# A change to a kernel

A Trainium2 kernel in Tile. Each change is traced through the code before it is run; then its result is given, and at the end why.

## The inputs

From the reference program:

~~~python
D_MODEL = 1024
BATCH = 1
SEQ = 512
DEPTH = 2
N_A_LAYERS = DEPTH // 2
N_B_LAYERS = DEPTH - N_A_LAYERS
CONV_WIDTH = 3
D_FF = 2816
N_HEADS = 8
QK_NOPE_DIM = 128
QK_ROPE_DIM = 64
V_HEAD_DIM = 128
Q_LORA_RANK = 512
KV_LORA_RANK = 256
ROPE_THETA = 10000.0
RMS_EPS = 1e-6
Q_BLOCK = 128
kernel_name = "yoco_shortconv_mla_convffn_trunk"
_drawn_inputs = setup_inputs
def setup_inputs(seed: int = 0) -> dict:
    key = jax.random.key(seed)
    ks = jax.random.split(key, 24)
    f32 = jnp.float32
    def w(k, shape, fan_in):
        return jax.random.normal(k, shape, f32) * (fan_in ** -0.5)
    def gain(k, shape):
        return 1.0 + 0.02 * jax.random.normal(k, shape, f32)
    return {
        "x": jax.random.normal(ks[0], (BATCH, SEQ, D_MODEL), f32),
        "a_mix_norm": gain(ks[1], (N_A_LAYERS, D_MODEL)),
        "a_w_in": w(ks[2], (N_A_LAYERS, D_MODEL, 3 * D_MODEL), D_MODEL),
        "a_conv": w(ks[3], (N_A_LAYERS, CONV_WIDTH, D_MODEL), CONV_WIDTH),
        "a_w_out": w(ks[4], (N_A_LAYERS, D_MODEL, D_MODEL), D_MODEL),
        "b_mix_norm": gain(ks[5], (N_B_LAYERS, D_MODEL)),
        "b_w_dq": w(ks[6], (N_B_LAYERS, D_MODEL, Q_LORA_RANK), D_MODEL),
        "b_q_norm": gain(ks[7], (N_B_LAYERS, Q_LORA_RANK)),
        "b_w_uq": w(ks[8], (N_B_LAYERS, Q_LORA_RANK, N_HEADS * (QK_NOPE_DIM + QK_ROPE_DIM)), Q_LORA_RANK),
        "b_w_o": w(ks[9], (N_B_LAYERS, N_HEADS * V_HEAD_DIM, D_MODEL), N_HEADS * V_HEAD_DIM),
        "kv_in_norm": gain(ks[10], (D_MODEL,)),
        "w_dkv": w(ks[11], (D_MODEL, KV_LORA_RANK + QK_ROPE_DIM), D_MODEL),
        "kv_norm": gain(ks[12], (KV_LORA_RANK,)),
        "w_ukv": w(ks[13], (KV_LORA_RANK, N_HEADS * (QK_NOPE_DIM + V_HEAD_DIM)), KV_LORA_RANK),
        "ffn_norm": gain(ks[14], (DEPTH, D_MODEL)),
        "ffn_w_up": w(ks[15], (DEPTH, D_MODEL, 2 * D_FF), D_MODEL),
        "ffn_conv": w(ks[16], (DEPTH, CONV_WIDTH, 2 * D_FF), CONV_WIDTH),
        "ffn_w_down": w(ks[17], (DEPTH, D_FF, D_MODEL), D_FF),
        "final_norm": gain(ks[18], (D_MODEL,)),
    }
def setup_inputs(seed=0):
    import zlib
    import numpy as np
    out = dict(_drawn_inputs(seed))
    spreads = {}
    factors = {'b_mix_norm': 8.0,
     'b_q_norm': 8.0,
     'kv_in_norm': 8.0,
     'kv_norm': 8.0,
     'ffn_norm': 3.442,
     'final_norm': 2.9}
    for name, (base, spread) in spreads.items():
        noise = np.random.default_rng([zlib.crc32(name.encode()), seed]).standard_normal(out[name].shape)
        drawn = base * np.exp(spread * noise) if base else spread * noise
        out[name] = __import__('jax').numpy.asarray(drawn.astype(out[name].dtype))
    for name, factor in factors.items():
        out[name] = (out[name] * factor).astype(out[name].dtype)
    return out
~~~

## The kernel

This version passes the check below.

~~~python
from contextlib import ExitStack
import numpy as np
import concourse.bass as bass
import concourse.tile as tile
from concourse import mybir
from concourse.masks import make_identity
from concourse._compat import with_exitstack
F32 = mybir.dt.float32
F32R = mybir.dt.float32r
AF = mybir.ActivationFunctionType
ALU = mybir.AluOpType
AX = mybir.AxisListType
P = 128
T = 512
D = 1024
KD = D // P
Q = T // 2
DFF = 2816
NFF = DFF // P
PARTS = [(0, 4), (4, 8), (8, 12), (12, 16), (16, 22)]
HID = 8
FFN = [[("p", 0), ("p", 1), ("Q", 2)], [("p", 0), ("p", 1), ("p", 2), ("p", 3)]]
for _l in range(2):
    FFN[_l] += [("Q", 4 + 2 * _i, _i // 2, 4 * (_i % 2), 4 * (_i % 2) + 4) for _i in range(6)]
    FFN[_l] += [("Q", 16, 3, 0, 2), ("Q", 18, 3, 2, 4), ("p", 20), ("p", 21), ("D", 3, 4, 8)]
FFN[0] += [("E", 4)]
FFN[1] += [("R", 0), ("R", 1), ("E", 4)]
NH = 8
EPS = 1e-6
SCALE = 192 ** -0.5
CB = 8
NEG = -3.0e38
G_MIX, G_FFN, G_KV, G_B, G_Q, G_C = 0, 8, 24, 32, 40, 44
C_A = 46
C_F = C_A + 24
NV = C_F + 2 * 3 * 2 * NFF
ORDER = [("v", 0), ("v", 1), ("r", 0), ("p", 0), ("p", 1)]
for _h in range(NH):
    ORDER += [("s", _h)] + ([("a", _h - 1)] if _h else [("r", 1), ("t", 0)])
    if _h < 6:
        ORDER += [("p", _h + 2)]
    elif _h == 6:
        ORDER += [("w", 1, 4, 8)]
    else:
        ORDER += [("w", 2, 4, 6)]
    ORDER += [("t", _h)] if _h else []
    ORDER += {3: [("w", 0, 0, 4)], 4: [("w", 0, 4, 8)], 5: [("w", 1, 0, 4)], 6: [("w", 2, 0, 4)],
              7: [("w", 2, 6, 8)]}.get(_h, [])
ORDER += [("a", 7), ("w", 3, 0, 8)]
def slots(layer):
    out = []
    for what, *a in FFN[layer]:
        if what == "Q":
            out += [(p, a[0]) for p in ("P1", "P2", "P6", "P5", "P7")]
            if len(a) > 1:
                out.append(("D", *a[1:]))
            out += [("P4", a[0]), ("P3", a[0])]
        else:
            out.append((what, *a))
    return out
MIX = {2: [0, "P1", "P2", "P6", "P5", "P7", 1, "P4", "P3"], 6: ["P1", "P2", "P6", "P5", "P7", 0, "P4", "P3", 1]}
MIX[4] = MIX[2]
PROD = {"P1": ("W11", "B", True, 0), "P2": ("W12", "A", True, 2), "P6": ("S2", "B", False, 6),
        "P5": ("S1", "C", True, 4), "P7": ("S3", "B", False, 5), "P4": ("W22", "B", False, 7),
        "P3": ("S4", "C", False, 3)}
class Plan:
    def __init__(self):
        self.kinds, self.loads, self.part = [], [], []
    def plain(self, blocks):
        for b in blocks:
            self.part.append(b)
            if len(self.part) == CB:
                self.kinds.append(("plain", []))
                self.loads.append(self.part)
                self.part = []
    def cols(self, name, m, ks):
        self.plain((name, k, m) for k in ks)
    def prod(self, p, name, *cols):
        assert not self.part
        kind = PROD[p][0]
        new = {"W11": ["11", "21", "22"], "W12": ["12"]}.get(kind, [])
        self.kinds.append((kind, new))
        for r in new:
            row, half = int(r[0]) - 1, int(r[1]) - 1
            self.loads.append([(name, 2 * i + half, cols[row] + s) for s in range(2) for i in range(KD // 2)])
def plan():
    p = Plan()
    for k in range(KD):
        for t in (1, 2, 0):
            p.cols("win", t * KD, [k])
    for t in (1, 2, 0):
        p.cols("win", t * KD + 1, range(KD))
    for m in range(2, KD, 2):
        for what in MIX[m]:
            if what in (0, 1):
                p.cols("win", m + what, range(KD))
            else:
                p.prod(what, "win", KD + m, 2 * KD + m)
    for m in range(KD):
        p.cols("wout", m, range(KD))
    def ffn(layer):
        for what, j, *h in slots(layer):
            if what == "p":
                p.cols(f"up{layer}", j, range(KD))
                p.cols(f"up{layer}", NFF + j, range(KD))
            elif what == "D" or what == "E" and layer == 0:
                for m in range(*(h or (0, KD))):
                    p.cols(f"dn{layer}", m, range(*PARTS[j]))
            elif what == "E":
                for half in range(2):
                    for k in range(*PARTS[j]):
                        p.plain(("dn1", k, 4 * half + c) for c in range(4))
            elif what != "R":
                p.prod(what, f"up{layer}", j, NFF + j)
    ffn(0)
    for k in range(KD):
        p.plain(("wd", k, m) for m in range(3))
    for m in range(4):
        p.cols("wq", m, range(KD))
    for what, n, *ms in ORDER:
        if what == "v":
            for k in range(2):
                p.plain(("wv", k, m) for m in range(4 * n, 4 * n + 4))
        elif what == "r":
            for m in range(2):
                p.cols("rope", 2 * n + m, range(4))
        elif what == "p":
            p.cols("wk", n, range(2))
            p.cols("qn", n, range(4))
        elif what == "w":
            for m in range(*ms):
                p.cols("wo", m, (2 * n, 2 * n + 1))
    ffn(1)
    assert not p.part
    return p
class Weights:
    def __init__(self, nc, pool, src):
        self.nc, self.pool, self.src = nc, pool, src
        self.kinds = plan().kinds
        self.n = len(self.kinds)
        self.raw, self.ready, self.done, self.pos = 0, [], 0, 0
        self.first, self.group, self.extra = [], {}, None
    def tile(self, tag, d, pool=None, bufs=3):
        return (pool or self.pool).tile([P, CB * P], d, tag=tag, name=f"{tag}{self.raw}_{len(self.ready)}", bufs=bufs)
    def load(self, t, a=0, z=CB):
        s = slice(a * P, z * P)
        self.nc.sync.dma_start(t[:, s], self.src[self.raw][:, s])
        if z == CB:
            self.raw += 1
        return t
    def raw_tile(self):
        return self.tile("wraw", F32)
    def spare(self, role):
        return self.tile("x" + role, F32, self.extra, 1)
    def split(self, raw, a=0, z=CB):
        if a == 0:
            pool, n = (self.extra, 1) if self.extra and len(self.ready) % 4 == 3 else (self.pool, 3)
            self.ready.append(tuple(self.tile(t, F32R, pool, n) for t in ("whi", "wlo")))
        hi, lo = (t[:, a * P:z * P] for t in self.ready[-1])
        raw = raw[:, a * P:z * P]
        self.nc.scalar.activation(hi, raw, AF.Copy)
        self.nc.vector.tensor_tensor(lo, raw, hi, op=ALU.subtract)
    def prepare(self):
        c = len(self.ready)
        (kind, new), g = self.kinds[c], self.group
        for r in new:
            g[r] = self.load(self.raw_tile() if r == "11" else self.spare(r))
        if kind == "plain":
            raw = self.first.pop(0) if self.first else self.load(self.raw_tile())
        elif kind == "W11":
            g["s3"] = self.spare("s3")
            self.add(g["s3"], g["11"], g["21"])
            raw = g["11"]
        elif kind == "S2":
            g["s2"] = self.spare("s2")
            self.add(g["s2"], g["s3"], g["22"])
            raw = g["s2"]
        elif kind == "S1":
            raw = g["21"]
            self.add_to(raw, g["22"])
        elif kind == "S3":
            raw = g["s3"]
        elif kind == "S4":
            raw = g["s2"]
            self.add_to(raw, g["12"])
        else:
            raw = g[kind[1:]]
        self.split(raw)
    def add(self, o, a, b):
        self.nc.vector.tensor_tensor(o, a, b, op=ALU.add)
    def add_to(self, a, b):
        self.nc.gpsimd.dma_start(a, b, accum_op=ALU.add)
    def ahead(self):
        while len(self.ready) < min(self.n, self.done + (4 if self.extra else 3)):
            self.prepare()
    def take(self, n=1):
        o = self.pos
        assert o + n <= CB and self.kinds[self.done][0] == "plain"
        self.ahead()
        hi, lo = self.ready[self.done]
        self.pos += n
        if self.pos == CB:
            self.pos, self.done = 0, self.done + 1
        return hi[:, o * P:(o + n) * P], lo[:, o * P:(o + n) * P]
    def chunk(self, kind):
        assert self.pos == 0 and self.kinds[self.done][0] == kind
        self.ahead()
        self.done += 1
        return self.ready[self.done - 1]
@with_exitstack
def trunk(ctx: ExitStack, tc: tile.TileContext, xT, wst, pvec, tabs, sign, gfin, out):
    nc = tc.nc
    V, S, G, PE = nc.vector, nc.scalar, nc.gpsimd, nc.tensor
    def open_(name, side):
        p = tc.tile_pool(name=name, bufs=1, side=side, reuse_waits="tile")
        return p, p.__enter__()
    def close(p):
        p[0].__exit__(None, None, None)
    cp = ctx.enter_context(tc.tile_pool(name="cp", bufs=1, side="left"))
    wp = ctx.enter_context(tc.tile_pool(name="wp", bufs=1, side="left"))
    ap_ = ctx.enter_context(tc.tile_pool(name="ap", bufs=1, side="left"))
    pp = ctx.enter_context(tc.tile_pool(name="pp", bufs=4, space=bass.MemoryType.PSUM))
    def pad(pool, n):
        pool.tile([P, n // 4], F32, name=nm("pad"), bufs=1)
    uid = [0]
    def nm(s):
        uid[0] += 1
        return f"{s}_{uid[0]}"
    turn_ = [0]
    def bank(tag=None):
        if tag is None:
            turn_[0] ^= 1
            tag = f"p{turn_[0]}"
        return pp.tile([P, T], F32, tag=tag, name=nm("ps"), bufs=4)
    W = Weights(nc, wp, wst)
    pad(ctx.enter_context(tc.tile_pool(name="rp", bufs=1, side="right")), 32)
    pad(ap_, 32)
    sg = ap_.tile([P, 1], F32, name="sg")
    ss = [ap_.tile([P, 8], F32, name=f"ss{tb}") for tb in range(4)]
    pv = cp.tile([P, NV], F32, name="pv")
    G.dma_start(pv[:, :G_FFN], pvec[:, :G_FFN])
    ident = cp.tile([P, P], F32, name="ident")
    make_identity(nc, ident)
    ones_f = cp.tile([P, P], F32, name="ones_f")
    nc.gpsimd.memset(ones_f, 1.0)
    ones = cp.tile([P, P], F32R, name="ones")
    V.tensor_copy(ones, ones_f)
    S.activation(ones_f, ones_f, AF.Copy)
    def col(c):
        return pv[:, c:c + 1]
    def mm3(ps, w, a, start, stop):
        (wh, wl), (ah, al, *halves) = w, a
        if halves:
            for b in range(2):
                o, p, q = (t[:, b * Q:b * Q + Q] for t in (ps, ah, al))
                PE.matmul(o, wh, p, start=start and b == 0, stop=False, skip_group_check=True)
                PE.matmul(o, wh, q, start=False, stop=False, skip_group_check=True)
                PE.matmul(o, wl, p, start=False, stop=stop, skip_group_check=True)
            return
        PE.matmul(ps, wh, ah, start=start, stop=False)
        PE.matmul(ps, wh, al, start=False, stop=False)
        PE.matmul(ps, wl, ah, start=False, stop=stop)
    def gemm(slabs, mid=None, tag=None):
        ps = bank(tag)
        n = len(slabs)
        for i, a in enumerate(slabs):
            if mid and i == n // 2:
                mid()
            mm3(ps, W.take(), a, i == 0, i == n - 1)
        return ps
    def pair(pool, tag, bufs):
        return (pool.tile([P, T], F32R, tag=tag + "H", name=nm(tag + "H"), bufs=bufs),
                pool.tile([P, T], F32R, tag=tag + "L", name=nm(tag + "L"), bufs=bufs))
    def split(pool, tag, bufs, src, gain=None):
        hi, lo = pair(pool, tag, bufs)
        if gain is None:
            S.activation(hi, src, AF.Copy)
            V.tensor_tensor(lo, src, hi, op=ALU.subtract)
        else:
            S.activation(hi, src, AF.Copy, scale=gain)
            V.scalar_tensor_tensor(lo, src, gain, hi, op0=ALU.mult, op1=ALU.subtract)
        return hi, lo
    def spread2(ps, parts):
        for b in range(2):
            for i, d in enumerate(parts):
                o, d = (t[:, b * Q:b * Q + Q] for t in (ps, d))
                PE.matmul(o, ones, d, start=i == 0 and b == 0, stop=i == 1, skip_group_check=True)
    padded = []
    def hidden(pool, n, src):
        o = split(pool, "hid", n, src)
        if pool not in padded:
            padded.append(pool)
            pad(pool, 320)
        return *o, True
    class Norm:
        def __init__(self):
            self.acc = ap_.tile([P, T], F32, tag="acc", name=nm("acc"), bufs=1)
            self.n = 0
        def add(self, src):
            if self.n == 0:
                S.activation(self.acc, src, AF.Square)
            else:
                sq = ap_.tile([P, T], F32, tag="sq", name=nm("sq"), bufs=2)
                S.activation(sq, src, AF.Square)
                V.tensor_tensor(self.acc, self.acc, sq, op=ALU.add)
            self.n += 1
        def sums(self, tag=None):
            hi, lo = (ap_.tile([P, T], F32R, tag="sq", name=nm("na"), bufs=2) for _ in range(2))
            S.activation(hi, self.acc, AF.Copy)
            V.tensor_tensor(lo, self.acc, hi, op=ALU.subtract)
            ps = bank(tag)
            spread2(ps, (hi, lo))
            c = ap_.tile([P, 16], F32, tag="nc", name=nm("nc"), bufs=2)
            d = ap_.tile([P, T], F32, tag="sq", name=nm("nd"), bufs=2)
            for b in range(4):
                bs = slice(b * P, b * P + P)
                V.tensor_tensor_reduce(out=d[:, bs], in0=ps[:, bs], in1=ident, scale=1.0, scalar=0.0,
                                       op0=ALU.mult, op1=ALU.add, accum_out=c[:, b:b + 1])
            v, t, r, e = (c[:, 4 * i:4 * i + 4] for i in range(4))
            V.tensor_scalar(v, v, 1.0 / (self.n * P), EPS, op0=ALU.mult, op1=ALU.add)
            S.activation(t, v, AF.Sqrt)
            V.reciprocal(r, t)
            V.tensor_tensor(t, v, r, op=ALU.mult)
            V.tensor_tensor(t, t, r, op=ALU.mult)
            V.tensor_scalar(t, t, -0.5, 1.5, op0=ALU.mult, op1=ALU.add)
            V.tensor_tensor(r, r, t, op=ALU.mult)
            rh = ap_.tile([P, 4], F32R, tag="nh", name=nm("nh"), bufs=2)
            S.activation(rh, r, AF.Copy)
            V.tensor_tensor(e, r, rh, op=ALU.subtract)
            self.d, self.r = [], ap_.tile([P, T], F32, tag="rstd", name=nm("rstd"), bufs=2)
            for x in (rh.bitcast(F32), e):
                d = ap_.tile([P, T], F32R, tag="sq", name=nm("nd"), bufs=2)
                for b in range(4):
                    V.tensor_scalar(d[:, b * P:b * P + P], ident, x[:, b:b + 1], None, op0=ALU.mult)
                self.d.append(d)
        def spread(self, tag=None):
            ps = bank(tag)
            spread2(ps, self.d)
            S.activation(self.r, ps, AF.Copy)
    def conv(pool, tag, src, c, step, bufs=2):
        o = pool.tile([P, T], F32, tag=tag, name=nm(tag), bufs=bufs)
        S.activation(o, src, AF.Copy, scale=col(c + 2 * step))
        V.scalar_tensor_tensor(o[:, 1:], src[:, :T - 1], col(c + step), o[:, 1:], op0=ALU.mult, op1=ALU.add)
        V.scalar_tensor_tensor(o[:, 2:], src[:, :T - 2], col(c), o[:, 2:], op0=ALU.mult, op1=ALU.add)
        return o
    def scaled(pool, tag, ps, r, bufs=2):
        o = pool.tile([P, T], F32, tag=tag, name=nm(tag), bufs=bufs)
        V.tensor_tensor(o, ps, r, op=ALU.mult)
        return o
    def start_x(xp):
        pad(xp, 192)
        x = [tuple(xp.tile([P, 8 * 256], F32R, tag="x" + t, name=nm("x" + t), bufs=KD // 2) for t in "HL")
             for _ in range(KD // 2)]
        pad(xp, 320)
        return x
    def slab(x, k, c):
        hi, lo = (t[:, (k % 2) * T:(k % 2) * T + T] for t in x[k // 2])
        S.activation(hi, h[k], AF.Copy, scale=col(c + k))
        V.scalar_tensor_tensor(lo, h[k], col(c + k), hi, op0=ALU.mult, op1=ALU.subtract)
        return hi, lo, True
    def product(p, x, a):
        kind, b, begins, xb = PROD[p]
        if b not in a:
            a[b] = bank("p0")
        ps, (wh, wl) = a[b], W.chunk(kind)
        for i in range(KD // 2):
            ah, al = (t[:, xb * Q:xb * Q + Q] for t in x[i])
            for s in range(2):
                w = slice((s * KD // 2 + i) * P, (s * KD // 2 + i) * P + P)
                o, z = ps[:, s * Q:s * Q + Q], i == KD // 2 - 1
                PE.matmul(o, wh[:, w], ah, start=begins and i == 0 and s == 0, stop=False, skip_group_check=True)
                PE.matmul(o, wl[:, w], ah, start=False, stop=False, skip_group_check=True)
                PE.matmul(o, wh[:, w], al, start=False, stop=z, skip_group_check=True)
    class Out:
        def __init__(self, pool, tag, bufs, fa, fb):
            self.ps, self.t, self.pool, self.tag, self.bufs, self.f = {}, [None, None], pool, tag, bufs, (fa, fb)
        def part(self, n, half):
            return self.t[n][:, :, half * Q:half * Q + Q]
        def keep(self, n, half):
            if self.t[n] is None:
                self.t[n] = self.pool.tile([P, 2, T], F32, tag=self.tag, name=nm(self.tag), bufs=self.bufs)
            S.activation(self.part(n, half), self.bank("B"), AF.Copy)
        def bank(self, b):
            return self.ps[b].rearrange("p (s t) -> p s t", s=2)
        def out(self, n, half, b=None):
            o, f = self.part(n, half), self.f[n]
            if f is not None:
                f = bass.AP(f.tensor, f.offset + half * Q, [f.ap[0], [0, 2], [1, Q]])
            if b:
                V.tensor_tensor(o, self.bank(b), o, op=ALU.add)
            src = o if b else self.bank("B")
            if n:
                V.scalar_tensor_tensor(o, src, -1.0, f, op0=ALU.mult, op1=ALU.mult)
            elif f is not None:
                V.tensor_tensor(o, src, f, op=ALU.mult)
    def xsums(x, i, c0, room=None):
        q = Q
        v, w = (room() if room else W.spare(t) for t in (("s3", "s2"), ("12", "22"))[i % 2])
        for k in (2 * i, 2 * i + 1):
            S.activation(v[:, (k % 2) * T:(k % 2) * T + T], h[k], AF.Copy, scale=col(c0 + k))
        x11, x12, x21, x22 = (v[:, b * q:b * q + q] for b in range(4))
        t1, t3, n2, t4 = (w[:, b * q:b * q + q] for b in range(4))
        V.tensor_tensor(t1, x11, x12, op=ALU.subtract)
        V.tensor_tensor(t3, x22, x12, op=ALU.subtract)
        V.scalar_tensor_tensor(n2, t1, -1.0, x22, op0=ALU.mult, op1=ALU.subtract)
        V.scalar_tensor_tensor(t4, n2, -1.0, x21, op0=ALU.mult, op1=ALU.subtract)
        hi, lo = (t[:, 4 * q:] for t in x[i])
        S.activation(hi, w, AF.Copy)
        V.tensor_tensor(lo, w, hi, op=ALU.subtract)
    fin, r = [], {}
    def residual(half):
        tp = [bank() for _ in range(4)]
        for tb in range(4):
            for k in range(4):
                PE.transpose(tp[tb][:, k * P:k * P + P], h[4 * half + k][:, tb * P:tb * P + P], ident)
        for tb in range(4):
            r[tb, half] = ap_.tile([P, T], F32, tag="h", name=nm("r"), bufs=KD)
            S.activation(r[tb, half], tp[tb], AF.Copy)
    def ffn(fp, layer, x, rstd, last, late=()):
        q = Q
        hid, pend, acc, first = {}, [], {}, []
        hg = [(*(t[:, (k % 2) * T:(k % 2) * T + T] for t in x[k // 2]), True) for k in range(KD)]
        def work(n):
            for _ in range(min(n, len(pend))):
                pend.pop(0)()
        def tail(j, g, u):
            def conv1(src, n):
                c = C_F + layer * 6 * NFF + n * NFF + j
                o = bank("p1")
                S.activation(o, src, AF.Copy, scale=col(c + 4 * NFF))
                V.scalar_tensor_tensor(o[:, 1:], src[:, :T - 1], col(c + 2 * NFF), o[:, 1:], op0=ALU.mult, op1=ALU.add)
                V.scalar_tensor_tensor(o[:, 2:], src[:, :T - 2], col(c), o[:, 2:], op0=ALU.mult, op1=ALU.add)
                return o
            def one():
                sg = fp.tile([P, T], F32, tag="sg", name=nm("sg"), bufs=1)
                S.activation(sg, conv1(g, 0), AF.Silu)
                cell.append(sg)
            def two():
                o = conv1(u, 1)
                V.tensor_tensor(o, o, cell[0], op=ALU.mult)
                hid[j] = hidden(fp, HID, o)
            cell = []
            pend.extend([one, two])
        def pair(j, pss):
            xs = fp.tile([P, 2, T], F32, tag="xs", name=nm("xs"), bufs=3)
            for n in range(2):
                V.tensor_tensor(xs[:, n], pss[n], rstd[0], op=ALU.mult)
            tail(j, xs[:, 0], xs[:, 1])
        def after(p, j):
            a = acc[j]
            if p == "P1":
                a.keep(0, 0)
            elif p == "P6":
                a.keep(0, 1)
            elif p == "P7":
                if ("Q", j) in FFN[layer]:
                    a.keep(1, 1)
                    work(len(pend))
                else:
                    work(len(pend))
                    a.keep(1, 1)
                a.out(0, 0, "A")
                a.out(1, 1, "C")
            elif p == "P4":
                a.out(1, 0)
            elif p == "P3":
                a.out(0, 1, "C")
                for s in range(2):
                    tail(j + s, a.t[0][:, s], a.t[1][:, s])
        def step(part, m):
            ps = gemm([hid[j] for j in range(*PARTS[part])], None, "p1")
            V.tensor_tensor(h[m], ps, h[m], op=ALU.add)
        for what, j, *hs in slots(layer):
            if what == "p":
                none = rstd[0] is None
                if j == NFF - 1:
                    W.extra = None
                tag = "p0" if none and not first else "p1"
                pss = [gemm(hg, (lambda: norm.sums("p0")) if none and first else None, tag)]
                work(1)
                pss.append(gemm(hg, None, tag))
                if none and not first:
                    first.append((j, pss))
                    continue
                if none:
                    norm.spread("p0")
                    rstd[0] = norm.r
                    pair(*first[0])
                    pair(j, pss)
                    for f in late:
                        f()
                    continue
                work(1 if j < 4 else len(pend))
                pair(j, pss)
                work(1)
            elif what == "D":
                for m in range(*hs):
                    step(j, m)
                    work(1)
            elif what == "E":
                last(j, hid, work)
            elif what == "R":
                work(len(pend))
                residual(j)
            else:
                if what == "P1":
                    acc[j] = Out(fp, "xs", 3, rstd[0], rstd[0])
                product(what, x, acc[j].ps)
                after(what, j)
                work(1)
        work(len(pend))
    h, hg = [], []
    norm = Norm()
    xp = open_("x0", "left")
    W.extra, x = xp[1], start_x(xp[1])
    def load_x(n):
        for _ in range(n):
            t = ap_.tile([P, T], F32, tag="h", name=nm("h"), bufs=KD)
            nc.sync.dma_start(t, xT[len(h)])
            h.append(t)
    def split_x(n):
        for _ in range(n):
            hg.append(slab(x, len(hg), G_MIX))
    warm = bank()
    for i in range(24):
        PE.matmul(warm[:, :P], ones, ones, start=True, stop=True)
    w0 = [W.raw_tile() for _ in range(3)]
    load_x(1)
    W.load(w0[0], 0, 3)
    load_x(1)
    W.load(w0[0], 3, 8)
    load_x(1)
    W.load(w0[1])
    load_x(2)
    W.load(w0[2])
    load_x(3)
    nc.sync.dma_start(pv[:, G_FFN:], pvec[:, G_FFN:])
    split_x(1)
    W.split(w0[0], 0, 3)
    split_x(1)
    W.split(w0[0], 3, 8)
    split_x(1)
    W.split(w0[1])
    split_x(2)
    W.split(w0[2])
    split_x(3)
    fpp, fm = open_("f0", "right"), open_("fm", "right")
    fp = fm[1]
    rstd = None
    ys = []
    ys = [None] * KD
    def room():
        return fp.tile([P, 2 * T], F32, tag="gx", name=nm("gx"), bufs=3)
    def factor(m, cn):
        o = fp.tile([P, T], F32, tag="gc", name=nm("gc"), bufs=2)
        c = C_A + m
        S.activation(o, cn, AF.Copy, scale=col(c + 2 * KD))
        V.scalar_tensor_tensor(o[:, 1:], cn[:, :T - 1], col(c + KD), o[:, 1:], op0=ALU.mult, op1=ALU.add)
        V.scalar_tensor_tensor(o[:, 2:], cn[:, :T - 2], col(c), o[:, 2:], op0=ALU.mult, op1=ALU.add)
        return o
    def gate(m, ps, cc):
        V.tensor_tensor(ps, ps, rstd, op=ALU.mult)
        V.tensor_tensor(ps, ps, cc, op=ALU.mult)
        ys[m] = hidden(fpp[1], KD, ps)
    def mix(m, pc, ph, pb):
        t = room()
        cn, hn = t[:, :T], t[:, T:]
        V.tensor_tensor(hn, ph, r2, op=ALU.mult)
        V.tensor_tensor(cn, pc, hn, op=ALU.mult)
        gate(m, pb, factor(m, cn))
    pss = [[bank() for _ in range(3)]]
    for k in range(KD):
        for ps in pss[0]:
            mm3(ps, W.take(), hg[k], k == 0, k == KD - 1)
    for k in range(KD):
        norm.add(h[k])
    pad(ap_, 128)
    pss.append([gemm(hg, norm.sums)])
    for i in range(2):
        xsums(x, i, G_MIX, room)
    pss[1].append(gemm(hg))
    pss[1].append(gemm(hg, norm.spread))
    rstd = norm.r
    r2 = ap_.tile([P, T], F32, tag="rstd", name=nm("r2"), bufs=2)
    S.activation(r2, rstd, AF.Square)
    mix(0, *pss[0])
    for i in range(2, 4):
        xsums(x, i, G_MIX, room)
    mix(1, *pss[1])
    for m in range(2, KD, 2):
        a = Out(fp, "gx", 3, None, r2)
        b, cc = {}, []
        for p in MIX[m]:
            if p in (0, 1):
                b[p] = gemm(hg, None, "p1")
                continue
            product(p, x, a.ps)
            if p == "P1":
                a.keep(0, 0)
            elif p == "P6":
                a.keep(0, 1)
            elif p == "P7":
                a.keep(1, 1)
                a.out(0, 0, "A")
                a.out(1, 1, "C")
            elif p == "P4":
                a.out(1, 0)
            elif p == "P3":
                a.out(0, 1, "C")
                for s in range(2):
                    cn = a.t[0][:, s]
                    V.tensor_tensor(cn, cn, a.t[1][:, s], op=ALU.mult)
                    cc.append(factor(m + s, cn))
                    if s in b:
                        gate(m + s, b.pop(s), cc[s])
        if b:
            gate(m + 1, b[1], cc[1])
    close(fm)
    norm, x = Norm(), [tuple(xp[1].tile([P, 8 * 256], F32R, tag="x" + t, name=nm("x" + t), bufs=KD // 2) for t in "HL")
                       for _ in range(KD // 2)]
    for m in range(KD):
        ps = gemm(ys)
        V.tensor_tensor(h[m], ps, h[m], op=ALU.add)
        slab(x, m, G_FFN)
        norm.add(h[m])
        if m % 2:
            xsums(x, m // 2, G_FFN)
    close(fpp)
    fpp = open_("f1", "right")
    hp, hg = [], []
    def last0(part, hid, work):
        nonlocal norm
        work(1)
        close(xp)
        hp.append(open_("hg1", "left"))
        norm = Norm()
        for m in range(KD):
            if m == 1:
                work(4)
            ps = gemm([hid[j] for j in range(*PARTS[part])], None, "p0")
            V.tensor_tensor(h[m], ps, h[m], op=ALU.add)
            hg.append(split(hp[0][1], "hg", KD, h[m], col(G_KV + m)))
            norm.add(h[m])
    ffn(fpp[1], 0, x, [None], last0)
    close(fpp)
    hp = hp[0]
    ao = open_("ao", "right")
    aa = open_("at", "right")
    at = aa[1]
    if True:
        mask = at.tile([P, T], F32, name="mask")
        ct = at.tile([P, 2, T], F32, name="ct")
        nc.sync.dma_start(mask, tabs[2])
        nc.sync.dma_start(ct, tabs[0:2].rearrange("n p t -> p n t"))
        nc.sync.dma_start(sg, sign)
        cos, sin = (ct[:, i, :] for i in range(2))
        pd = [bank() for _ in range(3)]
        hb = []
        for k in range(KD):
            for ps in pd:
                mm3(ps, W.take(), hg[k], k == 0, k == KD - 1)
            hb.append(split(hp[1], "hg", KD, h[k], col(G_B + k)))
            if k == 3:
                norm.sums()
            if k == 6:
                norm.spread()
                rstd = norm.r
        hg = hb
        cn, norm = [], Norm()
        for i in range(2):
            cn.append(scaled(at, "tm", pd[i], rstd, 5))
            norm.add(cn[i])
        kr = scaled(at, "tm", pd[2], rstd, 5)
        ks = at.tile([P, T], F32, tag="tm", name="ks", bufs=5)
        for i in range(4):
            nc.sync.dma_start(ks[32 * i:32 * i + 32, :], kr[32 * (i ^ 1):32 * (i ^ 1) + 32, :])
        def query(ps):
            t = scaled(at, "tm", ps, rstd, 5)
            normq.add(t)
            ql.append(split(at, "ql", 4, t, col(G_Q + len(ql))))
        ql, ckv = [], []
        pq = [gemm(hg)]
        pq.append(gemm(hg, norm.sums))
        normq = Norm()
        query(pq[0])
        pq.append(gemm(hg))
        query(pq[1])
        pq.append(gemm(hg, norm.spread))
        for i in range(2):
            V.tensor_tensor(cn[i], cn[i], norm.r, op=ALU.mult)
            ckv.append(split(at, "ckv", 2, cn[i], col(G_C + i)))
        query(pq[2])
        query(pq[3])
        vs, kro = {}, []
        def values(half):
            wv = [W.take(4) for _ in range(2)]
            for tb in range(4):
                ps = bank()
                for k in range(2):
                    (wh, wl), (ch, cl) = wv[k], ckv[k]
                    ts_ = slice(tb * P, tb * P + P)
                    PE.matmul(ps, ch[:, ts_], wh, start=k == 0, stop=False)
                    PE.matmul(ps, ch[:, ts_], wl, start=False, stop=False)
                    PE.matmul(ps, cl[:, ts_], wh, start=False, stop=k == 1)
                vs[tb, half] = split(hp[1], "hg", KD, ps)
                if half == 1 and tb == 0:
                    normq.sums()
            if half == 0:
                G.tensor_tensor(kr, kr, cos, op=ALU.mult)
                G.tensor_tensor(ks, ks, sin, op=ALU.mult)
                V.scalar_tensor_tensor(kr, ks, sg, kr, op0=ALU.mult, op1=ALU.add)
                kro.extend(split(at, "kr", 1, kr))
        qr = []
        def rope(half):
            pa, pb = gemm(ql), gemm(ql, None if half else normq.spread)
            a, b = (scaled(at, "tm", ps, normq.r, 5) for ps in (pa, pb))
            t, u = (at.tile([P, T], F32, tag="tm", name=nm("rp"), bufs=5) for _ in range(2))
            V.tensor_tensor(u, b, sin, op=ALU.mult)
            V.tensor_tensor(t, a, cos, op=ALU.mult)
            V.tensor_tensor(a, a, sin, op=ALU.mult)
            V.tensor_tensor(b, b, cos, op=ALU.mult)
            V.tensor_tensor(t, t, u, op=ALU.subtract)
            V.tensor_tensor(a, a, b, op=ALU.add)
            s1, s2 = split(ao[1], "o", 4, t), split(ao[1], "o", 4, a)
            for i in range(4):
                q = at.tile([P, T], F32R, tag="qr", name=nm("qr"), bufs=NH)
                for r, s in enumerate((s1[0], s2[0], s1[1], s2[1])):
                    nc.sync.dma_start(q[32 * r:32 * r + 32, :].bitcast(F32), s[32 * i:32 * i + 32, :].bitcast(F32))
                qr.append(q)
        qk, es, pts, os_, sums = {}, {}, {}, {}, {}
        def project(hd):
            pk, pq = gemm(ckv), gemm(ql)
            kn = split(at, "kn", 2, pk)
            qf = scaled(at, "tm", pq, normq.r, 5)
            qk[hd] = kn, split(at, "qs", 2, qf)
        def scores(hd):
            kn, qn = qk.pop(hd)
            for i in range(4):
                n = (i + 1) * P
                qs = slice(i * P, i * P + P)
                sp = bank()
                PE.matmul(sp[:, :n], qn[0][:, qs], kn[0][:, :n], start=True, stop=False)
                PE.matmul(sp[:, :n], qn[0][:, qs], kn[1][:, :n], start=False, stop=False)
                PE.matmul(sp[:, :n], qn[1][:, qs], kn[0][:, :n], start=False, stop=False)
                PE.matmul(sp[:, :n], qr[hd][:, qs], kro[0][:, :n], start=False, stop=False)
                PE.matmul(sp[:, :n], qr[hd][:, qs], kro[1][:, :n], start=False, stop=True)
                e = at.tile([P, n], F32, tag=f"e{i}", name=nm("e"), bufs=1)
                st = at.tile([P, 32], F32, tag="st", name=nm("st"), bufs=4)
                V.tensor_tensor_reduce(out=e, in0=sp[:, :n], in1=mask[:, T - n:], scale=1.0, scalar=NEG,
                                       op0=ALU.add, op1=ALU.max, accum_out=st[:, 0:1])
                V.tensor_scalar(st[:, 1:2], st[:, 0:1], -SCALE, None, op0=ALU.mult)
                S.activation(e, e, AF.Exp, bias=st[:, 1:2], scale=SCALE, accum_out=st[:, 2:3])
                V.reciprocal(st[:, 3:4], st[:, 2:3])
                V.tensor_scalar(e, e, st[:, 3:4], None, op0=ALU.mult)
                es[i] = e
        def turn(hd):
            pts[hd] = pt = [at.tile([P, 1664], F32R, tag=f"pt{i}", name=nm("pt"), bufs=1) for i in range(2)]
            for i in range(4):
                n = (i + 1) * P
                tp = bank()
                for j in range(i + 1):
                    PE.transpose(tp[:, j * P:j * P + P], es[i][:, j * P:j * P + P], ident)
                src = tp[:, :n].rearrange("p (j c) -> p j c", c=P)
                dst = [bass.AP(x.tensor, x.offset + i * P, [x.ap[0], [384, i + 1], [1, P]]) for x in pt]
                S.activation(dst[0], src, AF.Copy)
                V.tensor_tensor(dst[1], src, dst[0], op=ALU.subtract)
        def attend(hd):
            ps, pt = bank(), pts.pop(hd)
            for j in range(4):
                vh, vl = (x[:, (hd % 4) * P:(hd % 4) * P + P] for x in vs[j, hd // 4])
                ph, pl = (x[:, 512 * j:384 * j + 512] for x in pt)
                o = ps[:, j * P:]
                PE.matmul(o, vh, ph, start=j == 0, stop=False)
                PE.matmul(o, vh, pl, start=False, stop=False)
                PE.matmul(o, vl, ph, start=False, stop=j == 3)
            os_[hd] = split(ao[1], "o", 4, ps)
        norm = Norm()
        def output(g, m0, m1):
            nonlocal aa, xp, x
            if g == 3:
                close(aa)
                close(hp)
                xp = open_("x1", "left")
                W.extra, x = xp[1], start_x(xp[1])
            for m in range(m0, m1):
                ps = gemm([os_[2 * g], os_[2 * g + 1]])
                V.tensor_tensor(h[m], ps, h[m], op=ALU.add)
                if g == 3:
                    slab(x, m, G_FFN + KD)
                    norm.add(h[m])
        for what, *a in ORDER:
            {"v": values, "r": rope, "p": project, "s": scores, "t": turn, "a": attend, "w": output}[what](*a)
    close(ao)
    fpp = open_("f2", "right")
    fp = fpp[1]
    if True:
        def store(tb):
            for i in range(2):
                x, c, gf = r[tb, i], ss[tb][:, 7:8], fin[0]
                if i == 0 or tb == 2:
                    S.activation(x, x, AF.Copy, scale=c)
                else:
                    V.scalar_tensor_tensor(x, x, c, gf[:, T:], op0=ALU.mult, op1=ALU.mult)
                nc.sync.dma_start(out[tb * P:tb * P + P, i * T:i * T + T], x)
        def last1(part, hid, work):
            work(99)
            close(xp)
            fin.extend([open_("fin", "left")])
            fin.insert(0, fin[0][1].tile([P, D], F32, name="gf"))
            nc.sync.dma_start(fin[0], gfin.partition_broadcast(P))
            for half in range(2):
                down1(part, half, hid)
        def down1(part, half, hid):
            ks = list(range(*PARTS[part]))
            n, gf, last = len(ks), fin[0], half == 1
            ws = [None] * n
            cuts = [[(0, T)]] * 4
            if last:
                cuts = cuts[:3] + [[(0, T // 2), (T // 2, T)]]
            ps = [[bank() for _ in c] for c in cuts]
            def step(tb, k, i):
                a, z = cuts[tb][i]
                (wh, wl), (ah, al) = (x[:, a:z] for x in ws[k]), (x[:, tb * P:tb * P + P] for x in hid[ks[k]][:2])
                o = ps[tb][i][:, :z - a]
                PE.matmul(o, ah, wh, start=k == 0, stop=False)
                PE.matmul(o, ah, wl, start=False, stop=False)
                PE.matmul(o, al, wh, start=False, stop=k == n - 1)
            nk = 0 if last else n
            for k in range(nk):
                ws[k] = W.take(4)
                for tb in range(4):
                    for i in range(len(cuts[tb])):
                        step(tb, k, i)
            for k in range(nk, n):
                ws[k] = W.take(4)
            for tb in range(4):
                x, c = r[tb, half], [ss[tb][:, i:i + 1] for i in range(8)]
                for i, (a, z) in enumerate(cuts[tb]):
                    for k in range(nk, n):
                        step(tb, k, i)
                    V.tensor_tensor(x[:, a:z], ps[tb][i][:, :z - a], x[:, a:z], op=ALU.add)
                    if True:
                        sq = ap_.tile([P, T], F32, tag="sq", name=nm("sq"), bufs=2)
                        if len(cuts[tb]) == 1:
                            S.activation(sq[:, a:z], x[:, a:z], AF.Square, accum_out=c[half + i])
                        else:
                            V.tensor_tensor_reduce(out=sq[:, a:z], in0=x[:, a:z], in1=x[:, a:z], scale=1.0,
                                                   scalar=0.0, op0=ALU.mult, op1=ALU.add, accum_out=c[half + i])
                if half == 0:
                    V.tensor_tensor(x, x, gf[:, :T], op=ALU.mult)
                    V.tensor_scalar(c[3], c[0], 1.0 / D, EPS, op0=ALU.mult, op1=ALU.add)
                if last:
                    for i in range(len(cuts[tb])):
                        V.scalar_tensor_tensor(c[3], c[1 + i], 1.0 / D, c[3], op0=ALU.mult, op1=ALU.add)
                    S.activation(c[4], c[3], AF.Sqrt)
                    V.reciprocal(c[5], c[4])
                    V.scalar_tensor_tensor(c[6], c[5], c[5], c[3], op0=ALU.mult, op1=ALU.mult)
                    V.tensor_scalar(c[6], c[6], -0.5, 1.5, op0=ALU.mult, op1=ALU.add)
                    V.tensor_tensor(c[7], c[5], c[6], op=ALU.mult)
                    if tb == 2:
                        G.tensor_tensor(x, x, gf[:, T:], op=ALU.mult)
                    store(tb)
        ffn(fp, 1, x, [None], last1, [lambda i=i: xsums(x, i, G_FFN + KD) for i in range(KD // 2)])
    close(fpp)
    close(fin[1])
    assert W.done == W.n
def _blocks(w):
    k, m = w.shape
    return w.reshape(k // P, P, m // P, P).transpose(0, 2, 1, 3)
def _stream(i):
    wd = i["w_dkv"]
    ukv = i["w_ukv"].reshape(256, NH, 2, P)
    uq = i["b_w_uq"][0].reshape(512, NH, 192)
    rope = uq[:, :, 128:].reshape(512, 2, 4, 2, 32).transpose(0, 1, 3, 2, 4).reshape(512, 512)
    b = {
        "win": i["a_w_in"][0], "wout": i["a_w_out"][0],
        "up0": i["ffn_w_up"][0], "up1": i["ffn_w_up"][1], "dn0": i["ffn_w_down"][0], "dn1": i["ffn_w_down"][1],
        "wd": np.concatenate([wd[:, :256], wd[:, 256:], wd[:, 256:]], axis=1), "wq": i["b_w_dq"][0],
        "wk": ukv[:, :, 0].reshape(256, D), "wv": ukv[:, :, 1].reshape(256, D),
        "rope": rope, "qn": uq[:, :, :128].reshape(512, D), "wo": i["b_w_o"][0],
    }
    b = {k: _blocks(w) for k, w in b.items()}
    loads = plan().loads
    a = np.empty((len(loads), P, CB, P), np.float32)
    for c, blocks in enumerate(loads):
        for o, (name, k, m) in enumerate(blocks):
            a[c, :, o] = b[name][k, m]
    return a.reshape(len(loads), P, CB * P)
def _vectors(i):
    def c(v):
        return np.asarray(v).reshape(-1, P).T
    parts = [c(i["a_mix_norm"][0]), c(i["ffn_norm"][0]), c(i["ffn_norm"][1]), c(i["kv_in_norm"]),
             c(i["b_mix_norm"][0]), c(i["b_q_norm"][0]), c(i["kv_norm"]), c(i["a_conv"][0]),
             c(i["ffn_conv"][0]), c(i["ffn_conv"][1])]
    return np.ascontiguousarray(np.concatenate(parts, axis=1))
def _tables():
    f = np.float32
    inv = f(1.0) / (f(10000.0) ** (np.arange(0, 64, 2, dtype=f) / f(64)))
    ang = np.arange(T, dtype=f)[None, :] * inv[:, None]
    c, s = np.cos(ang), np.sin(ang)
    mask = np.zeros((P, T), f)
    mask[:, T - P:] = np.where(np.arange(P)[None, :] <= np.arange(P)[:, None], 0.0, NEG)
    return np.stack([np.tile(c, (4, 1)), np.tile(s, (4, 1)), mask]).astype(f)
def kernel(**inputs):
    import concourse.bacc as bacc
    from concourse.bass_utils import run_bass_kernel_spmd
    i = {k: np.asarray(v) for k, v in inputs.items()}
    arrays = {
        "xT": np.ascontiguousarray(i["x"][0].T).reshape(KD, P, T),
        "wst": _stream(i),
        "pvec": _vectors(i),
        "tabs": _tables(),
        "sign": np.repeat(np.array([-1, 1, -1, 1], np.float32), 32).reshape(P, 1),
        "gfin": np.ascontiguousarray(i["final_norm"]),
    }
    nc = bacc.Bacc("TRN2", target_bir_lowering=False, num_devices=1)
    args = [nc.dram_tensor(k, a.shape, F32, kind="ExternalInput").ap() for k, a in arrays.items()]
    args.append(nc.dram_tensor("out", (T, D), F32, kind="ExternalOutput").ap())
    with tile.TileContext(nc) as tc:
        trunk(tc, *args)
    r = run_bass_kernel_spmd(nc, [arrays], core_ids=[0])
    return r.results[0]["out"].reshape(1, T, D)
~~~

## The check

Each version is built for the chip and then run in the instruction-level simulator with its race detector on. The run must end, and the outputs must be finite and agree with the reference within bounds. A version can fail by a data race, a semaphore race, a deadlock, NaN or inf, wrong values, a read of memory that it has not written, or a refusal by the build. The simulator fills memory that was never written with NaN and refuses most reads of bytes that still belong to an earlier tile. Tile gives a tile its slot at its first write; tiles of one tag take their slots in the order in which the code first writes them, while other ready work may be reordered; a deadlock over slots is found when the kernel is built.

## Change 1, to the kernel above

~~~diff
--- before.py
+++ after.py
@@ -19,10 +19,10 @@
 NFF = DFF // P
 PARTS = [(0, 4), (4, 8), (8, 12), (12, 16), (16, 22)]
 HID = 8
-FFN = [[("p", 0), ("p", 1), ("Q", 2)], [("p", 0), ("p", 1), ("p", 2), ("p", 3)]]
+FFN = [[("p", 0), ("p", 1), ("Q", 2)] for _ in range(2)]
 for _l in range(2):
     FFN[_l] += [("Q", 4 + 2 * _i, _i // 2, 4 * (_i % 2), 4 * (_i % 2) + 4) for _i in range(6)]
-    FFN[_l] += [("Q", 16, 3, 0, 2), ("Q", 18, 3, 2, 4), ("p", 20), ("p", 21), ("D", 3, 4, 8)]
+    FFN[_l] += [("Q", 16, 3, 0, 2), ("Q", 18, 3, 2, 4), ("Q", 20, 3, 4, 6), ("D", 3, 6, 8)]
 FFN[0] += [("E", 4)]
 FFN[1] += [("R", 0), ("R", 1), ("E", 4)]
 NH = 8
@@ -142,9 +142,9 @@
         self.first, self.group, self.extra = [], {}, None
     def tile(self, tag, d, pool=None, bufs=3):
         return (pool or self.pool).tile([P, CB * P], d, tag=tag, name=f"{tag}{self.raw}_{len(self.ready)}", bufs=bufs)
-    def load(self, t, a=0, z=CB):
+    def load(self, t, a=0, z=CB, by=None):
         s = slice(a * P, z * P)
-        self.nc.sync.dma_start(t[:, s], self.src[self.raw][:, s])
+        (by or self.nc.sync).dma_start(t[:, s], self.src[self.raw][:, s])
         if z == CB:
             self.raw += 1
         return t
@@ -238,7 +238,7 @@
     sg = ap_.tile([P, 1], F32, name="sg")
     ss = [ap_.tile([P, 8], F32, name=f"ss{tb}") for tb in range(4)]
     pv = cp.tile([P, NV], F32, name="pv")
-    G.dma_start(pv[:, :G_FFN], pvec[:, :G_FFN])
+    S.dma_start(pv[:, :G_FFN], pvec[:, :G_FFN])
     ident = cp.tile([P, P], F32, name="ident")
     make_identity(nc, ident)
     ones_f = cp.tile([P, P], F32, name="ones_f")
@@ -473,8 +473,6 @@
         for what, j, *hs in slots(layer):
             if what == "p":
                 none = rstd[0] is None
-                if j == NFF - 1:
-                    W.extra = None
                 tag = "p0" if none and not first else "p1"
                 pss = [gemm(hg, (lambda: norm.sums("p0")) if none and first else None, tag)]
                 work(1)
@@ -506,6 +504,8 @@
                 if what == "P1":
                     acc[j] = Out(fp, "xs", 3, rstd[0], rstd[0])
                 product(what, x, acc[j].ps)
+                if what == "P7" and j == NFF - 2:
+                    W.extra = None
                 after(what, j)
                 work(1)
         work(len(pend))
@@ -522,14 +522,13 @@
         for _ in range(n):
             hg.append(slab(x, len(hg), G_MIX))
     warm = bank()
-    for i in range(24):
-        PE.matmul(warm[:, :P], ones, ones, start=True, stop=True)
+    wide = bass.AP(ones.tensor, ones.offset, [ones.ap[0], [0, 4], [1, P]])
+    for i in range(9):
+        PE.matmul(warm.rearrange("p (a b) -> p a b", a=4), ones, wide, start=True, stop=True)
     w0 = [W.raw_tile() for _ in range(3)]
-    load_x(1)
-    W.load(w0[0], 0, 3)
-    load_x(1)
-    W.load(w0[0], 3, 8)
-    load_x(1)
+    W.load(w0[0], 0, 3, S)
+    W.load(w0[0], 3, 8, S)
+    load_x(3)
     W.load(w0[1])
     load_x(2)
     W.load(w0[2])
~~~

### Trace

1. The hunks, in order.
- `FFN`: layer 1 starts with `("p",0), ("p",1), ("Q",2)`, as layer 0 does, in place of four `p` entries. Both layers end with `("Q",20,3,4,6), ("D",3,6,8)` in place of `p20`, `p21`, `D(3,4,8)`. Touched: chunk order, tags `xs3`, `xs2`, `x12`, `x22`, `x21`, `whi`/`wlo`, `hid`.
- `Weights.load`: new argument `by`, the issuing engine.
- First `pv` load: issued by `S` instead of `G`.
- `if j == NFF - 1: W.extra = None` leaves the `p` branch. It comes back after the product `P7` of `j == NFF - 2`.
- Warm-up: 9 matmuls of 512 columns over a repeated `ones`, in place of 24 of 128. Touched: one `p` bank.
- Start: both pieces of `w0[0]` go on `S`, and three x loads come together.

2. Small start hunks. `ones` is `[128,128]` F32R. `wide` has dims [partition], [0,4], [1,128], so 4*128 = 512 elements per partition, all inside `ones`. The output `warm` viewed as 4 by 128 is 512 fp32, one 2 KiB bank, the limit the Trainium skill's PSUM page gives for one matmul. Each has `start=True`, and nothing reads the result. A repeated source is only a read. This closes.

3. DMAs on `S`. Each writes a disjoint column range of `w0[0]` or `pv`: 0..383 and 384..1023. `self.raw` advances only on `z == CB`, so both pieces use `src[0]`, and `w0[1]` uses `src[1]`. These are plain fp32 copies, allowed from ACT. Tile sets the waits before `W.split(w0[0], 0, 3)`. This closes.

4. The tail `("Q",20,3,4,6)`. `slots` yields P1, P2, P6, P5, P7, D(3,4,6), P4, P3. Each D of two columns over `PARTS[3]` has 2*4 = 8 blocks, one chunk, so `assert not self.part` holds. Columns 0-2, 2-4, 4-6 and 6-8 of part 3 are each covered once.

5. Is `W.extra = None` set too early? At P7, `chunk` runs `ahead()` with `done` on S3, so S3, the D chunk, W22 and S4 are prepared. The tiles `g["22"]`, `g["s2"]`, `g["12"]` already exist and S4 is prepared. No later `spare` is needed, and the remaining chunks are plain. This closes. The later limit is `done + 3`, which only shortens the look-ahead.

6. Are hid 20 and 21 complete for E? After P7 the queue is emptied. P3 adds 4 entries and runs one; D(3,6,8) runs two; `last0` starts with `work(1)`, which runs the fourth. Layer 1 empties the queue at `R`. `hid[20]` takes the slot of `hid[12]` after the m=6 step, while the m=7 gemm still reads hid 12. That gemm does not need hid 20, and its weights share the chunk already split, so the gemm can go first. This closes.

7. The head of layer 0. Its x sums are made in the `wout` loop, before `ffn` starts. The look-ahead there reaches at most three chunks past the current one, and the first four FFN chunks are plain. No weight spare of this FFN precedes those sums. This order is unchanged.

8. The head of layer 1. Its sums come from `late`: `[lambda i=i: xsums(x, i, G_FFN + KD) ...]`, called after the pair of j=1. Number the chunks from the start of this FFN:
- 0, 1: p0 gate and up
- 2, 3: p1 gate and up
- 4: W11, 5: W12, 6: S2, 7: S1, 8: S3, 9: W22, 10: S4

`W.extra` is set, so `ahead` runs while `len(self.ready) < self.done + 4`. During the takes of chunk 3, `done` is 3, so chunks up to 6 are prepared. That is before `for f in late: f()`.

9. What did these prepares allocate? Chunk 4: `g["21"]`, `g["22"]` and `g["s3"]`, all from `spare`. Chunk 5: `g["12"]`. Chunk 6: `g["s2"] = self.spare("s2")`, written by `add`. `spare` uses tag `"x" + role` with 1 buffer. In the earlier version chunks 4 to 7 were plain (p2, p3), so no spare of Q4 came before the sums.

10. Do the sums share those tags? `xsums` with no `room` takes `W.spare(t)` for `("s3", "s2")` when i is even and `("12", "22")` when i is odd. So the s2 tile of i=0 is a second tile on a one-slot tag. Its first write must wait for every access to `g["s2"]`.

11. Can the remaining accesses to `g["s2"]` happen first by reordering? The last ones belong to chunk 10: `add_to(raw, g["12"])` and the split that reads `raw`. The split writes a new `whi`/`wlo` pair. There are 3 slots in `wp` and 1 in `extra`, four in all, and first writes on a tag go in code order. With chunks 6, 7, 8 and 9 prepared, all four are held. Chunk 10 has to wait for one of them to be consumed.

12. Who consumes 6 to 9? P6 reads x quarter 6, P5 quarter 4, P7 quarter 5, P4 quarter 7. These quarters are `t[:, 4*q:]` of `x[i]`, written by `S.activation(hi, w, AF.Copy)` and the subtract in `xsums`, where `w` for i=0 is the new s2 tile. Every one of the four products loops over all `x[i]`, i=0 included. P1 and P2 read quarters 0 and 2, filled by `slab`, so they can finish, but they free only chunks 4 and 5.

13. The cycle is therefore: first write of the new s2, then release of `g["s2"]`, then the split of chunk 10, then a free weight slot, then one of P6/P5/P7/P4, then x quarters 4..7 of `x[0]`, then the new s2. The s3 tag alone might resolve: chunk 8 needs only the slot freed by P1. The s2 cycle has no such exit, as even a different order of products needs the same quarters.

14. Weighing. The start hunks, the tail and the `W.extra` move close. The head of layer 1 holds a slot cycle that depends only on code order and buffer counts, so it is met on every schedule. Tile tracks the accesses and holds the slot rather than letting bytes be overwritten, so a stale read or wrong values would not come first. The forecast is a deadlock over slots, found when the kernel is built.

Verdict before the run: it deadlocks (chance of passing: 3 in 100).

### Result

The version deadlocked.

~~~text
DeadlockException: Deadlock detected!
Tile wraw137_182_9314 (needed by I-9315, InstDMACopy from kernel.py::147) is waiting for a slot of tag 'wraw' of pool 'wp' (bufs=3); all of that tag's slots are held by wraw131_173_8964, wraw135_178_9151, wraw136_179_9192.
Tile x21138_182_9316 (needed by I-9317, InstDMACopy from kernel.py::147) is waiting for a slot of tag 'x21' of pool 'x1' (bufs=1); all of that tag's slots are held by x21132_173_8966.
Tile whi131_172_8927 (needed by I-8929, InstActivation from kernel.py::161) is waiting for a slot of tag 'whi' of pool 'wp' (bufs=3); all of that tag's slots are held by whi131_168_8709, whi131_169_8815, whi131_170_8852.
Tile xs3131_169_8793 (needed by I-8795, InstActivation from kernel.py::400) is waiting for a slot of tag 'xs3' of pool 'x1' (bufs=1); all of that tag's slots are held by xs3131_169_8773.
Tile xs2131_169_8774 (needed by I-8777, InstTensorTensor from kernel.py::403) is waiting for a slot of tag 'xs2' of pool 'x1' (bufs=1); all of that tag's slots are held by xs2131_168_8707.
Tile x12140_183_9377 (needed by I-9378, InstDMACopy from kernel.py::147) is waiting for a slot of tag 'x12' of pool 'x1' (bufs=1); all of that tag's slots are held by x12134_174_9006.
Tile x22139_182_9318 (needed by I-9319, InstDMACopy from kernel.py::147) is waiting for a slot of tag 'x22' of pool 'x1' (bufs=1); all of that tag's slots are held by x22133_173_8968.
If the tiles on a line above must be live at the same time, raise bufs= for their tag or give some of them another tag.
  line 918, in kernel: with tile.TileContext(nc) as tc:
~~~

## Trying a fix

Steps 8 to 13 found this. xs2131_169_8774, written at line 403 in xsums, waits on xs2131_168_8707 from chunk preparation, while whi131_172_8927 finds all three wp slots held. The layer 1 sums need room outside the spares; xs of fp has equal tiles, as gx does in the mixer.

~~~diff
--- before.py
+++ after.py
@@ -484,8 +484,8 @@
                     norm.spread("p0")
                     rstd[0] = norm.r
+                    for f in late:
+                        f()
                     pair(*first[0])
                     pair(j, pss)
-                    for f in late:
-                        f()
                     continue
                 work(1 if j < 4 else len(pend))
@@ -860,5 +860,8 @@
                         G.tensor_tensor(x, x, gf[:, T:], op=ALU.mult)
                     store(tb)
-        ffn(fp, 1, x, [None], last1, [lambda i=i: xsums(x, i, G_FFN + KD) for i in range(KD // 2)])
+        def sum_room():
+            return fp.tile([P, 2 * T], F32, tag="xs", name=nm("xs"), bufs=3)
+        ffn(fp, 1, x, [None], last1,
+            [lambda i=i: xsums(x, i, G_FFN + KD, sum_room) for i in range(KD // 2)])
     close(fpp)
     close(fin[1])
~~~

The eight sum tiles now pass through three existing 4 KiB slots before the pairs need them, and wait for no chunk. Quarters 4 to 7 can be written, so the products release their weights. No tag grows. The remaining head and tail match layer 0, whose order already got past scheduling. The risk is a hidden fault in layer 1's new tail or in pool closing; both look closed by count. Chance of passing: 87 in 100.

The patched version passed the check.

The run confirms that room outside the spares removes the fault and that no second one shows in this check; the patched version was not run on a chip. It cures the fault and keeps all of the change. The pairs' `xs` tiles now wait for slots that the sums release. No run tested moving `for f in late: f()` ahead of the pairs alone. The `wout` loop's sums still use spares, safe while the following chunks are plain.

## Why change 1 failed

The rule comes from the code and the message: tag `xs2` has one slot (`spare` passes 1), and a later tile waits until every access to its predecessor is done. Tile keeps first writes on a tag in code order. A later tile therefore must not be what its predecessor's release waits for.

Before the change, `("p", 2), ("p", 3)` protected the sums of layer 1. All seven chunks of this FFN that `ahead` had prepared by then were plain, so no weight spare of pool `x1` preceded the sums.

On a chip. The build stops while the instructions are being ordered, so no program exists and nothing reaches a chip.

The trace in hindsight. Steps 8 to 13 decided it. One detail in step 13 is false: "one of P6/P5/P7/P4". Only P6, P5 and P7 hold `wp` slots. Chunk 6 of that FFN is 168 in the tile names, so chunk 9 is 171, and 171 % 4 == 3 puts it in `extra`, so P4 would free nothing for chunk 172. Step 11 has the same slip in "wait for one of them", counted over four; three count.

Step 13's s3 remark holds: `xs3131_169_8773`, the tile of i=0, did get its slot. The patched version keeps the warm-up, the `S` loads, layer 1's new head, the Q20 tail and the moved `W.extra = None`, which settles those doubts for the check.

To carry over. When a schedule change moves a chunk kind that allocates one-slot spares earlier, count how far `ahead` prepares past the current chunk. Check that no spare is requested before other code using the same tags, if releasing it needs that code's result.
